# A change to a kernel

A Trainium2 kernel in raw Bass. Each change is traced through the code before it is run; then its result is given, and at the end why.

## The inputs

From the reference program:

~~~python
D_MODEL = 1024
BATCH = 1
SEQ = 512
DEPTH = 1
DEC_BATCH = 8
DEC_SEQ = 8
PAST_LEN = 1024
PAGE_SIZE = 128
HEAD_DIM = 64
N_Q_HEADS = D_MODEL // HEAD_DIM
N_KV_HEADS = 4
Q_PER_KV = N_Q_HEADS // N_KV_HEADS
ATTN_WIDTH = N_Q_HEADS * HEAD_DIM
KV_WIDTH = N_KV_HEADS * HEAD_DIM
Q_BLOCK = 128
D_INNER = 2 * D_MODEL
SSD_HEAD_DIM = 64
SSD_HEADS = D_INNER // SSD_HEAD_DIM
N_GROUPS = 4
HEADS_PER_GROUP = SSD_HEADS // N_GROUPS
D_STATE = 128
CONV_W = 4
CONV_CH = D_INNER + 2 * N_GROUPS * D_STATE
SSD_CHUNK = 128
D_FF = -(-8 * D_MODEL // (3 * 256)) * 256
EPS = 1e-6
IN_SIZES = (ATTN_WIDTH, KV_WIDTH, KV_WIDTH, D_INNER, CONV_CH, SSD_HEADS, D_MODEL, D_MODEL)
IN_WIDTH = sum(IN_SIZES)
kernel_name = "stickbreak_ssd_gated_hybrid_step"
~~~

The reference program's inputs, by name, type and shape:

~~~text
x_prompt: float32 [1, 512, 1024]
x_sample: float32 [8, 8, 1024]
cache_k: float32 [1, 80, 128, 4, 64]
cache_v: float32 [1, 80, 128, 4, 64]
page_table: int32 [8, 8]
state_ssm: float32 [1, 8, 32, 64, 128]
state_conv: float32 [1, 8, 3, 3072]
norm1_w: float32 [1, 1024]
w_in: float32 [1, 1024, 8736]
q_norm_w: float32 [1, 64]
k_norm_w: float32 [1, 64]
sb_bias: float32 [1, 16]
conv_w: float32 [1, 4, 3072]
conv_b: float32 [1, 3072]
dt_bias: float32 [1, 32]
a_log: float32 [1, 32]
d_skip: float32 [1, 32]
ssd_norm_w: float32 [1, 2048]
w_pa: float32 [1, 1024, 1024]
w_pb: float32 [1, 2048, 1024]
w_out: float32 [1, 1024, 1024]
norm2_w: float32 [1, 1024]
w_gate: float32 [1, 1024, 2816]
w_up: float32 [1, 1024, 2816]
w_down: float32 [1, 2816, 1024]
~~~

## The kernel

This version passes the check below. Parts that the changes do not touch are left out, as marked.

~~~python
from contextlib import ExitStack
import concourse.bass as bass
from concourse import mybir
F32 = mybir.dt.float32
F32R = mybir.dt.float32r
BF16 = mybir.dt.bfloat16
I32 = mybir.dt.int32
ALU = mybir.AluOpType
ACT = mybir.ActivationFunctionType
P = 128
D = 1024
KD = D // P
TP = 512
NB = 8
TD = 8
TS = NB * TD
T = TP + TS
HALF = T // 2
NC = TP // P
HD = 64
NQ = 16
NKV = 4
QG = NQ // NKV
PAGES = 8
DI = 2048
NH = 32
NG = 4
HG = NH // NG
PG = HG // 2
CH = 3072
CT = CH // P
# ... lines 32 to 38 left out
PART = 4
SEQS = NB // 2
ROWS = SEQS * TD
# ... lines 42 to 53 left out
def token_tiles():
    return [(c, P * c, P) for c in range(NC)] + [(NC, TP, TS)]
# ... lines 56 to 66 left out
def score_pieces(x):
# ... lines 68 to 70 left out
    pieces.sort(key=lambda piece: -piece[1])
    out, at = [], 0
# ... lines 73 to 96 left out
def build(nc, x_prompt, x_sample, cache_k, cache_v, page_table, state_ssm, state_conv, norm1_w, w_in,
# ... lines 98 to 123 left out
    with ExitStack() as ctx:
        def sb(name, shape, dt=F32, scope=ctx):
            return scope.enter_context(nc.sbuf_tensor(name, shape, dt))
        sems = {}
        def sem(name):
            if name not in sems:
                sems[name] = ctx.enter_context(nc.semaphore(name))
            return sems[name]
# ... lines 132 to 134 left out
        ones = sb("ones", [P, P])
        upto = sb("upto", [P, P])
        after = sb("after", [P, P])
        upto_b = sb("upto_b", [TS, TS])
# ... lines 139 to 143 left out
        PAR_N1, PAR_N2, PAR_SSD, PAR_D, PAR_Q, PAR_K = 0, 8, 16, 32, 48, 49
        pages_sb = sb("pages_sb", [1, NB * PAGES], I32)
# ... lines 146 to 155 stand in the diff
        conv_out = sb("conv_out", [P, CT, 27])
        w_raw = sb("w_raw", [P, 2, KD, P])
# ... lines 158 to 169 left out
        attn = ExitStack()
        not_before = sb("not_before", [P, P], BF16, attn)
        new_left = sb("new_left", [TD, NQ, TD], BF16, attn)
        new_right = sb("new_right", [TD, NB, TD], BF16, attn)
        pair_ones = conv_out[:, :, :].rearrange("p c k -> p (c k)")[:, 0:P]
        bias_all = sb("bias_all", [P, NQ], F32, attn)
# ... lines 176 to 182 stand in the diff
        wts_new = sb("wts_new", [P, NB, TD], F32, attn)
        q_pair = sb("q_pair", [P, NB, 2, 2 * QG * TD], F32, attn)
# ... lines 185 to 230 left out
        ssd = ExitStack()
# ... lines 232 to 242 left out
        bc_t = sb("bc_t", [P, 2, 2, T], F32, ssd)
        xs_t = sb("xs_t", [P, PG, T], F32, ssd)
        xdt = sb("xdt", [P, 5, HG, HD], F32, ssd)
        xend = sb("xend", [P, HG, HD], F32, ssd)
# ... lines 247 to 257 stand in the diff
        b_seq = sb("b_seq", [3 * ROWS, SEQS, P], F32R, ssd)
        xend_s = sb("xend_s", [3 * ROWS, 2, HG, HD], F32R, ssd)
        y_old = sb("y_old", [P, PG, TS], F32, ssd)
        y_seq = sb("y_seq", [P, P], F32, ssd)
# ... lines 262 to 270 stand in the diff
        y_rinv = decay[:, 0:5, :].rearrange("p h l -> p (h l)")[:, 0:T]
        ssd.close()
# ... lines 273 to 286 left out
        rinv2 = sb("rinv2", [P, T], F32, tail)
# ... lines 288 to 299 stand in the diff
        keys += [(w, n, j) for n in range(KD + 2) for w, j in (("ss", 0), ("ss", 1))]
# ... lines 301 to 312 stand in the diff
                if c < NC:
                    keys += [("old_t", g, b) for b in (2 * c, 2 * c + 1)]
                    keys += [(what, g, u) for u in (2 * c, 2 * c + 1) for what in ("y_seq_old", "new_state", "y_turn")]
            keys += [("state_out", g), ("y_ss", g, 0), ("y_ss", g, 1)]
            keys += [("conv_out", j) for j in range(6)] if g == NG - 1 else []
        use = {key: (n % 4, n // 4) for n, key in enumerate(keys)}
        N_USES = len(keys)
        bank_full = [sem(f"bank_full{i}") for i in range(4)]
        bank_read = [sem(f"bank_read{i}") for i in range(4)]
        def spare(key):
            return W[use[key][0]]
        def wait_full(eng, key):
            i, n = use[key]
            eng.wait_ge(bank_full[i], n + 1)
        def wait_read(eng, key):
            i, n = use[key]
            if n:
                eng.wait_ge(bank_read[i], n)
        block = ctx.enter_context(nc.Block())
        def half(base, step=0, i=0):
            return base // 2 + (step // 2) * i
        def f32(ap):
            return ap.bitcast(F32)
        def load_chunk(eng, src, c, step=0, i=0, width=P, tiles=KD, dst=None):
# ... lines 337 to 352 left out
        def wait_tile(eng, t, step=0, i=0):
            eng.wait_ge(tile_done, t + 1 + step * i)
        def wait_freed(eng, t, step=0, i=0):
            eng.wait_ge(tile_free[t % 2], half(t, step, i) + 2)
        def tile(t, rows=P):
# ... lines 358 to 401 left out
        for key in ssd_chunks:
# ... lines 403 to 405 left out
        def ssd_col(key):
            what, g, j = key
# ... lines 408 to 416 stand in the diff
            return xs_t[:, k % 4, :]
# ... lines 418 to 430 left out
        def wait_after_read(eng, key):
            i, n = use[key]
            eng.wait_ge(bank_read[i], n + 1)
# ... lines 434 to 473 left out
        def out_views(part):
            views = []
            t0 = TP + part * SEQS * TD
            for g in range(NKV):
                here = slice(g % 2 * HD, (g % 2 + 1) * HD)
                for e in range(2):
                    src = out_bank(part)[here, :].rearrange("p (b x t) -> p b x t", b=SEQS, t=TD)[:, :, QG * g + e:QG * (g + 1):2, :]
                    rows = slice(e * HD, (e + 1) * HD)
# ... lines 482 to 486 left out
        def page_of(eng, x, k):
            at = x["b"] * PAGES + x["part"] * PART + k
# ... lines 489 to 574 left out
        def _(pool):
# ... lines 576 to 578 left out
            def put(make, *args, **kwargs):
                if n_made[0]:
                    eng.wait_ge(made, n_made[0])
                n_made[0] += 1
                make(*args, **kwargs).then_inc(made, 1)
            def select(ap, op, base, pattern, cm, fill):
                put(eng.affine_select, out=ap, in_=ap, compare_op=op, fill=fill, base=base, pattern=pattern, channel_multiplier=cm)
            def rule(ap, value, conditions, fill):
                put(eng.memset, ap, value)
                for op, base, pattern, cm in conditions:
                    select(ap, op, base, pattern, cm, fill)
            ge, gt = ALU.is_ge, ALU.is_gt
# ... lines 591 to 594 left out
            rule(pair_ones[:, :], 1.0, [(ge, 0, [[-HD, 2], [0, HD]], 1), (ge, HD - 1, [[HD, 2], [0, HD]], -1)], 0.0)
            FIRST_CONST = n_made[0]
            sem_const_first.append(FIRST_CONST)
            rule(upto[:, :], 1.0, [(ge, 0, [[1, P]], -1)], 0.0)
# ... lines 599 to 605 stand in the diff
            rule(bias_pick[:, :], 1.0, [(ge, 0, [[-TD, NQ]], 1), (ge, TD - 1, [[TD, NQ]], -1)], 0.0)
            put(eng.memset, zero_col[:, :], 0.0)
            put(eng.memset, edge_new[:, :, :], 0.0)
# ... lines 609 to 619 stand in the diff
                put(eng.tensor_copy, in_seq_3[k * ROWS:(k + 1) * ROWS, :], in_seq[0:ROWS, 0:SEQS])
            sem_const_all.append(n_made[0])
            eng.dma_start(bias_all[:, :], sb_bias[0].partition_broadcast(P)).then_inc(sem("bias_in"), 16)
# ... lines 623 to 655 left out
            eng.wait_ge(sem("o_turned"), 2)
# ... lines 657 to 666 stand in the diff
                wait_freed(eng, T_PA + n)
                eng.dma_start(gated_dram[n], gate_out[:, n % 2, :]).then_inc(sem(f"gated_out{n % 2}"), 16)
# ... lines 669 to 685 left out
            def conv_tail(key):
# ... lines 687 to 691 left out
                eng.tensor_copy(conv_out[:, ct, 3:27].rearrange("p (b t) -> p b t", b=NB), seqs[:, :, TD:TD + 3]).then_inc(sem("conv_tails"), 1)
# ... lines 693 to 704 left out
            def spread_b(g, n):
                eng.tensor_tensor(b_seq[:, :, :], f32(b_hl[:, n, :]).unsqueeze(1).to_broadcast([3 * ROWS, SEQS, P]),
                                  in_seq_3[:, :].unsqueeze(2).to_broadcast([3 * ROWS, SEQS, P]), ALU.mult).then_inc(sem("b_seq_made"), 1)
# ... lines 708 to 724 stand in the diff
                conv_io(key)
            for g in range(NG):
# ... lines 727 to 732 left out
                for c in range(5):
# ... lines 734 to 740 left out
                    if g == NG - 1 and c == 1:
                        eng.wait_ge(sem("y_begun"), PG * NG)
# ... lines 743 to 752 left out
                    one, two = step_tiles(g, c)
# ... lines 754 to 771 left out
                eng.dma_start(ssm_prompt[0, 0, g * HG:(g + 1) * HG].rearrange("(j e) p n -> (e p) j n", e=2), state_out[:, :, :]).then_inc(sem("stored_prompt_state"), 16)
            for j in range(6):
                wait_after_read(eng, ("conv_out", j))
            rows = xdt[0:27].rearrange("p c h d -> p (c h d)")
# ... lines 776 to 780 left out
            eng.wait_ge(sem("stored_prompt_state"), 16 * NG)
# ... lines 782 to 803 left out
        def _(pe):
# ... lines 805 to 947 left out
            def new_values(part):
# ... lines 949 to 951 left out
                for b in range(SEQS):
                    for pair in range(2):
                        rows = slice(pair * HD, (pair + 1) * HD)
# ... lines 955 to 957 left out
            def weigh_values(x):
# ... lines 959 to 961 left out
                elif x["kind"] == "page":
# ... lines 963 to 966 left out
                    for k in range(PART):
                        n = page_number(x) + k
                        pe.wait_ge(sem(f"v_page_in{n // PART % (V_SLOTS // PART)}"), 16 * PART * (n // V_SLOTS + 1))
                        for pair in range(2):
                            rows = slice(pair * HD, (pair + 1) * HD)
# ... lines 972 to 1017 left out
            pe.sem_inc(tile_free[0], N_FILL - 1)
            for n in range(KD):
                c, t = C_PA + n, T_PA + n
                pe.wait_ge(split, c + 1)
                for k in range(KD):
                    if n == 0:
# ... lines 1024 to 1029 stand in the diff
                mask = after if c < NC else after_b
                pe.matmul(out[0:m, NH * c:NH * (c + 1)], mask[0:m, 0:m], dt_tok[0:m, c, NH:2 * NH], start=c == 0, stop=True, skip_group_check=True)
            for c in range(NC):
                pe.matmul(out[:, 256 + NH * c:256 + NH * (c + 1)], ones[:, :], dt_tok[:, c, NH:2 * NH], start=False, stop=True, skip_group_check=True)
            pe.wait_ge(sem("a_seq_made"), 1)
            for e in range(2):
# ... lines 1036 to 1048 stand in the diff
                c, t = chunk_of[key], tile_of[key]
                if 0 in slices:
# ... lines 1051 to 1053 left out
                for k in slices:
                    if key[0] == "pb":
                        n, k, last = k // PG, k % PG, PG - 1
                        cols = slice((k * 2 + n) * P, (k * 2 + n + 1) * P)
# ... lines 1058 to 1066 left out
            def by_token(g, key_after):
                pe.wait_ge(sem("conv_done"), 6 * (g + 1))
                for c, t0, m in token_tiles():
# ... lines 1070 to 1073 left out
                    mm.then_inc(bank_full[use[key][0]], 1)
# ... lines 1075 to 1081 left out
                mm.then_inc(bank_full[use[key][0]], 1)
# ... lines 1083 to 1087 left out
                mm.then_inc(bank_full[use[key][0]], 1)
                key = ("sample_bc", g)
                wait_read(pe, key)
# ... lines 1091 to 1118 stand in the diff
                    wait_read(pe, key)
                    wait_after_read(pe, ("state", g, c - 1))
                    for j in range(PG):
                        mm = pe.matmul(spare(key)[:, j * P:(j + 1) * P], state[:, j * P:(j + 1) * P],
                                       bc_t[:, g % 2, 1, c * P:(c + 1) * P], start=j == 0, stop=True, skip_group_check=True)
                    mm.then_inc(bank_full[use[key][0]], 1)
                if c < NC:
                    key = ("state", g, c)
                    wait_read(pe, key)
                    pe.wait_ge(sem("xend_made"), g * NC + c + 1)
                    pe.matmul(spare(key)[:, :], b_tok[:, c, :], xend[:, :, :].rearrange("p h d -> p (h d)")).then_inc(bank_full[use[key][0]], 1)
            def new_outputs(g, c):
                st = g * 5 + c
                m = P if c < NC else TS
                key = ("y_new", g, c)
                wait_read(pe, key)
                pe.wait_ge(sem("decay_made"), st + 1)
                for j in range(PG):
                    for e in range(2):
                        h = 2 * j + e
                        mm = pe.matmul(spare(key)[e * HD:(e + 1) * HD, j * P:j * P + m], xdt[0:m, c, h, :], decay[0:m, h, 0:m],
                                       start=j == 0, stop=True, skip_group_check=True)
                mm.then_inc(bank_full[use[key][0]], 1)
            def turn_old(g, b):
# ... lines 1143 to 1148 left out
                mm.then_inc(bank_full[use[key][0]], 1)
            def sequences(g, u):
# ... lines 1151 to 1154 left out
                at = TP + half * ROWS
# ... lines 1156 to 1158 left out
                mm.then_inc(bank_full[use[key][0]], 1)
# ... lines 1160 to 1163 left out
                pe.matmul(spare(key)[:, :], xend_s[:, half, 2 * j:2 * j + 2, :].rearrange("p h d -> p (h d)"),
                          b_seq[:, :, :].rearrange("p b n -> p (b n)")).then_inc(bank_full[use[key][0]], 1)
            def turn_y(g, u):
# ... lines 1167 to 1169 left out
                pe.transpose(spare(key)[:, 0:P], y_seq[:, :], ident[:, :]).then_inc(bank_full[use[key][0]], 1)
# ... lines 1171 to 1174 left out
            for g in range(NG):
                by_token(g, around)
# ... lines 1177 to 1189 stand in the diff
                    gemm(two, range(2, 4) if one else range(5, 6))
                    sequences(g, 2 * c)
                    gemm(two, range(4, 6) if one else range(6, 7))
                    turn_y(g, 2 * c)
                    sequences(g, 2 * c + 1)
# ... lines 1195 to 1201 stand in the diff
                for key in later:
                    gemm(key)
# ... lines 1204 to 1209 left out
                mm.then_inc(bank_full[use[key][0]], 1)
                for key in before:
                    gemm(key)
                for j in range(PG):
                    pe.wait_ge(sem("y_squared"), PG * g + j + 1)
                    for h in range(2):
# ... lines 1216 to 1219 left out
                        if j == PG - 1:
                            mm.then_inc(bank_full[use[key][0]], 1)
# ... lines 1222 to 1295 left out
        def _(act):
# ... lines 1297 to 1408 left out
            def stick(x):
# ... lines 1410 to 1419 left out
                else:
                    for piece in score_pieces(x):
                        h = 2 * x["p"] + piece["e"]
                        cols = slice(piece["at"], piece["at"] + piece["width"])
                        ins = eng.activation(beta[:, u % 4, cols], score_bank(u)[:, cols], ACT.Sigmoid, bias=bias_all[:, h:h + 1])
# ... lines 1425 to 1504 left out
                make_hi(C_PA + n + 1, after_tiles=T_PA + n)
# ... lines 1506 to 1529 stand in the diff
                eng.wait_ge(sem("conv_made"), n + 1)
# ... lines 1531 to 1566 left out
            def by_token(g):
# ... lines 1568 to 1572 left out
                eng.activation(b_tok[:, :, :].rearrange("p c n -> p (c n)"), spare(key)[:, :], ACT.Copy).then_inc(bank_read[use[key][0]], 1)
# ... lines 1574 to 1577 left out
                for n in range(2):
                    for k in (2, 1, 0):
                        ins = eng.activation(b_hl[k * ROWS:(k + 1) * ROWS, n, :], spare(key)[n * ROWS:(n + 1) * ROWS, 0:P], ACT.Copy)
                ins.then_inc(sem("b_hi_made"), 1)
            def xend_hi(g):
                eng.wait_ge(sem("xend_f_made"), g + 1)
                for n in range(2):
                    rows = xend_f[n * ROWS:(n + 1) * ROWS, :]
# ... lines 1586 to 1628 stand in the diff
                        eng.wait_ge(sem("early_z_in"), 16 * sum(k <= g for k, _ in Z_EARLY))
                        eng.activation(z_s[:, j, :], z_s[:, j, :], ACT.Silu).then_inc(sem("early_z_made"), 1)
            def sequence(g, b):
# ... lines 1632 to 1638 left out
                eng.activation(old_t[:, b % 2].rearrange("p j n -> p (j n)"), spare(key)[:, :], ACT.Copy).then_inc(bank_read[use[key][0]], 1)
            def y_rows(g, u):
# ... lines 1641 to 1643 left out
                    wait_full(eng, ("y_turn", (n - 1) // NB, (n - 1) % NB))
# ... lines 1645 to 1660 stand in the diff
                        next_hi(two)
                    for b in (2 * c, 2 * c + 1):
# ... lines 1663 to 1678 stand in the diff
                key = ("state_out", g)
                wait_full(eng, key)
                eng.wait_ge(sem("y_added"), NC * (g + 1))
                eng.activation(state_out[:, :, :].rearrange("p j n -> p (j n)"), spare(key)[:, :], ACT.Copy).then_inc(bank_read[use[key][0]], 1)
# ... lines 1683 to 1691 left out
                for h in range(2):
                    key = ("y_ss", g, h)
                    wait_full(eng, key)
                    eng.activation(y_root[:, HALVES[h]], spare(key)[:, 0:HALF], ACT.Ln, scale=1.0 / (PG * P), bias=eps_col[:, 0:1])\
                       .then_inc(bank_read[use[key][0]], 1)
# ... lines 1697 to 1700 left out
                    eng.wait_ge(sem("y_scaled"), PG * g + j + 1)
# ... lines 1702 to 1717 left out
            eng.wait_ge(sem("stored_prompt_state"), 16 * NG)
# ... lines 1719 to 1779 left out
        def _(dve):
# ... lines 1781 to 1868 left out
            def weigh(x):
# ... lines 1870 to 1887 left out
                for piece in score_pieces(x):
                    ins = later_product(x, slot, slice(piece["at"], piece["at"] + piece["width"]), piece["edge"], 1.0)
# ... lines 1890 to 1904 left out
            def outputs_lo(part):
                eng.wait_ge(sem("o_hi_made"), 2 * NKV * (part + 1))
                for src, hi, lo in out_views(part):
                    ins = eng.tensor_tensor(lo, src, f32(hi), ALU.subtract)
                ins.then_inc(sem("o_lo_made"), 1)
            def add_halves(p):
                if p:
                    eng.wait_ge(sem("pair_hi_made"), p)
                for e in range(2):
                    eng.wait_ge(sem("o_part_made"), 2 * p + e + 1)
                    rows = slice(e * HD, (e + 1) * HD)
# ... lines 1916 to 1941 left out
            for n in range(KD):
# ... lines 1943 to 1949 left out
                else:
                    eng.wait_ge(sem(f"gated_out{n % 2}"), 16 * (n // 2))
# ... lines 1952 to 1965 stand in the diff
                eng.wait_ge(sem("conv_heads"), n + 1)
# ... lines 1967 to 1970 left out
                for w in range(1, CW):
                    ins = eng.scalar_tensor_tensor(out=dst, in0=src[:, w:w + m], scalar=conv_par[:, w * CT + ct:w * CT + ct + 1],
# ... lines 1973 to 1975 left out
                ins.then_inc(sem("conv_made"), 1)
# ... lines 1977 to 1979 left out
            def empty(key):
# ... lines 1981 to 1983 left out
                elif key[0] == "pb":
                    _, g, n0 = key
                    for n in range(2):
                        wait_tile(eng, t + n)
                        dst = halves(pb_sum[:, n0 + n, :])
                        if g == 0:
                            ins = eng.tensor_copy(dst, tile(t + n))
                        else:
                            wait_freed(eng, tile_of[("pb", g - 1, n0)] + n)
                            ins = eng.tensor_tensor(dst, dst, tile(t + n), ALU.add)
# ... lines 1994 to 2000 left out
                   .then_inc(sem("xend_made"), 1)
# ... lines 2002 to 2020 left out
            def by_token(g):
# ... lines 2022 to 2033 left out
                for n in range(2):
                    ins = eng.tensor_tensor(b_hl[low, n, :], spare(key)[n * ROWS:(n + 1) * ROWS, 0:P], f32(b_hl[low, n, :]), ALU.subtract)
                ins.then_inc(sem("b_split"), 1)
                eng.tensor_tensor(cb_m[0:TS, NC, 0:TS], spare(key)[0:TS, P:P + TS], upto_b[:, :], ALU.mult).then_inc(bank_read[use[key][0]], 1)
# ... lines 2038 to 2043 left out
            def xend_lo(g):
                eng.wait_ge(sem("xend_hi_made"), g + 1)
                for n in range(2):
                    rows, other = slice(n * ROWS, (n + 1) * ROWS), slice((1 - n) * ROWS, (2 - n) * ROWS)
                    flat = [x.rearrange("p h d -> p (h d)") for x in (xend_s[other, n], f32(xend_s[rows, n]))]
                    ins = eng.tensor_tensor(flat[0], xend_f[rows, :], flat[1], ALU.subtract)
                ins.then_inc(sem("xend_s_made"), 1)
            def prepare(g, c):
# ... lines 2052 to 2073 stand in the diff
                        eng.tensor_tensor(e, e, spare(key).rearrange("p (j l) -> p j l", l=P), ALU.mult).then_inc(bank_read[use[key][0]], 1)
                        wait_after_read(eng, key)
# ... lines 2076 to 2078 left out
                    wait_full(eng, ("y_new", g, c))
                    eng.tensor_tensor(e, e, new, ALU.add).then_inc(bank_read[use[("y_new", g, c)][0]], 1)
                    wait_after_read(eng, ("y_new", g, c))
                    eng.tensor_tensor(y, y, e, ALU.add).then_inc(sem("y_added"), 1)
                if c < NC:
                    key = ("state", g, c)
                    wait_full(eng, key)
                    if c == 0:
                        if g:
                            wait_full(eng, ("state_out", g - 1))
                        eng.tensor_copy(state[:, :], spare(key)[:, :]).then_inc(bank_read[use[key][0]], 1)
# ... lines 2090 to 2095 left out
            def sequences(g, u):
# ... lines 2097 to 2099 left out
                for q in range(SEQS):
                    b = half * SEQS + q
                    ins = eng.scalar_tensor_tensor(out=old[:, u % 2, q, :], in0=old[:, u % 2, q, :], scalar=seq_decay[:, g * PG + j, b:b + 1],
                                                   in1=spare(key)[:, q * P:(q + 1) * P], op0=ALU.mult, op1=ALU.add)
                ins.then_inc(bank_read[use[key][0]], 1)
                key = ("y_turn", g, u)
                wait_full(eng, key)
                if g:
                    eng.wait_ge(sem("y_added"), NC * g)
                own = spare(key)[:, 0:SEQS * (ROWS + TD)].rearrange("p (b s) -> p b s", b=SEQS)[:, :, 0:TD]
                eng.tensor_copy(y_old[:, j, half * ROWS:(half + 1) * ROWS].rearrange("p (b t) -> p b t", b=SEQS), own)\
                   .then_inc(bank_read[use[key][0]], 1)
# ... lines 2112 to 2114 left out
            for g in range(NG):
                by_token(g)
# ... lines 2117 to 2123 stand in the diff
                            empty(one)
# ... lines 2125 to 2129 left out
                    if one and one[0] != "pb":
# ... lines 2131 to 2141 stand in the diff
                outputs(g, NC)
                for key in later:
                    slot(key)
                eng.wait_ge(sem("y_added"), NC * (g + 1))
                wait_after_read(eng, ("y_new", g, 0))
# ... lines 2147 to 2162 left out
                                             op0=ALU.mult, op1=ALU.mult).then_inc(sem("y_scaled"), 1)
                if g + 1 < NG:
                    scale_tokens(g + 1)
                for j in range(PG):
                    eng.wait_ge(sem("y_hi_made"), PG * g + j + 1)
                    high, low = y_parts(g)
                    ins = eng.tensor_tensor(low[:, j, :], y_t[:, j, :], f32(high[:, j, :]), ALU.subtract)
# ... lines 2170 to 2172 left out
            eng.wait_ge(sem("stored_prompt_state"), 16 * NG)
# ... lines 2174 to 2208 left out
            def ffn_tiles(i, first=False):
                for n in range(2):
                    c, t = C_FFN + 2 * n, T_FFN + 2 * n
                    one = bass.ds(2 * i + n, 1)
# ... lines 2213 to 2253 left out
def kernel(**inputs):
# ... lines 2255 to 2259 left out
    for name in _INS:
        a = np.ascontiguousarray(inputs[name])
        arrays[f"in_{name}"] = a
        args.append(nc.dram_tensor(f"in_{name}", a.shape, mybir.dt.from_np(a.dtype), kind="ExternalInput").ap())
    for name, shape in _OUTS:
        args.append(nc.dram_tensor(f"out_{name}", shape, F32, kind="ExternalOutput").ap())
# ... lines 2266 to 2268 left out
~~~

## The check

Each version is built for the chip and then run in the instruction-level simulator with its race detector on. The run must end, and the outputs must be finite and agree with the reference within bounds. A version can fail by a data race, a semaphore race, a deadlock, NaN or inf, wrong values, a read of memory that it has not written, or a refusal by the build. The simulator fills memory that was never written with NaN and refuses most reads of bytes that still belong to an earlier tile. The race detector takes semaphore waits and drains, with what follows from them, as order. Queue order serves between TensorE's matmuls and transposes, except in the row-tile case below; on another engine it does not order a compute instruction's write after an earlier compute instruction's read, whatever the distance. It also counts as data races, when nothing orders them, two engines on one PSUM bank and 32-partition quadrant, reads included; two matmuls from different row tiles of one tiling mode into one bank and quadrant; and two Pool instructions in which different Q7 cores both read or both write the same 16 partitions, the cores being counted from each operand's start partition. A wait on an engine's compute instruction covers its earlier compute instructions. Most reads of SBUF or PSUM bytes last written under another tensor's name are refused, padding included.

## Change 1, to the kernel above

~~~diff
--- before.py
+++ after.py
@@ -146,10 +146,6 @@
         stats = sb("stats", [P, 3, 5])
         eps_col = sb("eps_col", [P, 1])
         big_diag = sb("big_diag", [P, P], BF16)
-        past = sb("past", [P, P], BF16)
-        past_b = sb("past_b", [TS, TS], BF16)
-        group_part = sb("group_part", [P, NG, 4])
-        group_rows = sb("group_rows", [P, NG])
         dt_par = sb("dt_par", [NH, 3])
         dt_tok = sb("dt_tok", [P, 5, 2 * NH])
         conv_in = sb("conv_in", [P, CT, 24])
@@ -176,7 +172,6 @@
         bias_pick = sb("bias_pick", [P, NQ], F32, attn)
         bias_dec = sb("bias_dec", [P, 1], F32, attn)
         zero_col = sb("zero_col", [P, 1], F32, attn)
-        zeros = sb("zeros", [2 * NH, P], F32R, attn)
         edge_new = sb("edge_new", [P, NB, TD + 1], F32, attn)
         rest_new = sb("rest_new", [P, NB, TD + 1], F32, attn)
         after_new = sb("after_new", [P, NB, TD + 1], F32, attn)
@@ -247,11 +242,11 @@
         b_tok = sb("b_tok", [P, NC, P], F32, ssd)
         b_hl = sb("b_hl", [3 * ROWS, 2, P], F32R, ssd)
         cb_m = sb("cb_m", [P, 5, P], F32, ssd)
-        sum_rows = sb("sum_rows", [P, 2, HG, P], F32R, ssd)
-        sums = sb("sums", [P, T], F32R, ssd)
-        picks = sb("picks", [P, T + P + HD], F32R, ssd)
+        sum_rows = sb("sum_rows", [P, 2, HG, P], F32, ssd)
+        sums = sb("sums", [NH, T], F32, ssd)
+        sum_tok = sb("sum_tok", [P, 5, NH], F32, ssd)
         decay = sb("decay", [P, HG, P], F32, ssd)
-        e_t = sb("e_t", [P, PG, P], F32, ssd)
+        e_t = sb("e_t", [P, 2, PG, P], F32, ssd)
         state = sb("state", [P, HG * HD], F32, ssd)
         old = sb("old", [P, 2, SEQS, P], F32, ssd)
         old_t = sb("old_t", [P, 2, SEQS, P], F32, ssd)
@@ -262,9 +257,8 @@
         end_decay = sb("end_decay", [P, 5, NH], F32, ssd)
         chunk_decay = sb("chunk_decay", [P, NC, NH], F32, ssd)
         seq_decay = sb("seq_decay", [P, NH // 2, NB], F32, ssd)
-        a_signed = decay[:, 0:5, :].rearrange("p c (k h) -> p c k h", k=4)
         a_seq = conv_out[0:TS].rearrange("p c k -> p (c k)")[:, P:P + NH * NB].rearrange("p (h b) -> p h b", b=NB)
-        state_out = e_t
+        state_out = e_t[:, 0]
         conv_rows = [xdt[0:27, j].rearrange("p h d -> p (h d)") for j in range(5)] + [xend[0:27].rearrange("p h d -> p (h d)")]
         xend_f = old_t[0:TS, 1].rearrange("p j n -> p (j n)")
         y_root = old_t.rearrange("p s j n -> p (s j n)")[:, 0:T]
@@ -288,12 +282,7 @@
         y_tok = sb("y_tok", [P, 5, P], F32, tail)
         tail.close()
         gated_dram = nc.dram_tensor("gated_dram", (KD, P, T), F32, kind="Internal").ap()
-        ROW = P * (HG + 1)
-        sums_dram = nc.dram_tensor("sums_dram", (6, HG, HG * ROW), F32R, kind="Internal").ap()
-        def sums_diagonal(block):
-            return sums_dram[block].rearrange("a (h w) -> a h w", w=ROW)[:, :, 0:P]
-        def sums_matrix(block):
-            return sums_dram[block, :, 0:HG * HG * P].rearrange("a (h n) -> a h n", h=HG)
+        sums_dram = nc.dram_tensor("sums_dram", (5, NH, P), F32, kind="Internal").ap()
         gates_dram = nc.dram_tensor("gates_dram", (N_FILL, P, T), F32, kind="Internal").ap()
         keys = [("par", 0), ("par", 1), ("conv_in", 0), ("conv_in", 1)]
         keys += [("x", k, j) for k in range(KD) for j in range(2)]
@@ -301,12 +290,10 @@
         keys += [("v", n, c) for n in range(2) for c in range(5)] + [("k", c) for c in range(5)]
         keys += [("dt", 0)]
         FIRST_USES = len(keys)
-        keys += [("decays", 0), ("sums", 0), ("sums", 1)]
+        keys += [("sums", 0), ("sums", 1), ("decays", 0)]
         for g in range(NG):
             keys += [("x_tok", g, c) for c in range(5)] + [("b_tok", g), ("cb", g), ("sample_bc", g)]
             for c in range(5):
-                keys += [("seg", g, c, 0), ("seg", g, c, 1)]
-                keys += [("e", g, c)] if c else []
                 keys += [("y_chunk_old", g, c)] if 0 < c < NC else []
                 keys += [("state", g, c)] if c < NC else []
                 keys += [("y_new", g, c)]
@@ -408,9 +395,6 @@
             if what == "bc":
                 return (COL_B, COL_C)[j] + g * P
             return (COL_X if what == "x" else COL_Z) + (g * PG + j) * P
-        def last_sums(st):
-            g, c = st // 5, st % 5
-            return ("e", g, c) if c else ("seg", g, c, 1)
         def gate_b(k):
             return conv_src[:, k % 4, 0:T] if k % 4 < 2 else bc_t[:, 0, k % 4 - 2, :]
         def gated_a(k):
@@ -599,7 +583,6 @@
             rule(after[:, :], 1.0, [(gt, 0, [[-1, P]], 1)], 0.0)
             put(eng.memset, q_pair[:, :, :, :], 0.0)
             rule(big_diag[:, :], 0.0, [(ALU.not_equal, 0, [[-1, P]], 1)], BIG)
-            rule(past[:, :], 0.0, [(ge, 0, [[1, P]], -1)], 1.0)
             rule(not_before[:, :], 1.0, [(ge, 0, [[1, P]], -1)], 0.0)
             rule(new_left[:, :, :], BIG, [(ge, 0, [[0, NQ], [-1, TD]], 1)], 0.0)
             rule(new_right[:, :, :], 0.0, [(ALU.not_equal, 0, [[0, NB], [-1, TD]], 1)], 1.0)
@@ -609,11 +592,6 @@
             put(eng.memset, edge_new[:, :, TD:TD + 1], 1.0)
             put(eng.memset, rest_new[:, :, :], 0.0)
             rule(upto_b[:, :], 1.0, [(ge, 0, [[-TD, NB], [0, TD]], 1), (ge, 0, [[TD, NB], [1, TD]], -1)], 0.0)
-            rule(past_b[:, :], 0.0, [(ge, 0, [[-TD, NB], [0, TD]], 1), (ge, 0, [[TD, NB], [1, TD]], -1)], 1.0)
-            rule(group_part[:, :, :], 1.0, [(ge, 0, [[-HG, NG], [-NH, 4]], 1), (ge, HG - 1, [[HG, NG], [NH, 4]], -1)], 0.0)
-            put(eng.tensor_tensor, group_part[:, :, 0:2], group_part[:, :, 0:2], group_part[:, :, 2:4], ALU.add)
-            put(eng.tensor_tensor, group_rows[:, :], group_part[:, :, 0], group_part[:, :, 1], ALU.add)
-            put(eng.memset, f32(zeros[:, :]), 0.0)
             rule(after_b[:, :], 1.0, [(gt, 0, [[-TD, NB], [-1, TD]], 1), (ge, TD - 1, [[TD, NB], [0, TD]], -1)], 0.0)
             rule(in_seq[:, :], 1.0, [(ge, 0, [[-TD, NB]], 1), (ge, TD - 1, [[TD, NB]], -1)], 0.0)
             for k in range(3):
@@ -657,10 +635,6 @@
             wait_after_read(eng, ("dt", 0))
             eng.tensor_tensor(a_seq[:, :, :], in_seq[:, :].unsqueeze(1).to_broadcast([TS, NH, NB]),
                               dt_tok[0:TS, NC, NH:2 * NH].unsqueeze(2).to_broadcast([TS, NH, NB]), ALU.mult).then_inc(sem("a_seq_made"), 1)
-            for n in range(6):
-                eng.dma_start(sums_matrix(n), zeros[:, :].unsqueeze(1).to_broadcast([2 * NH, HG, P])).then_inc(sem("sums_cleared"), 16)
-            eng.wait_ge(sem("sums_cleared"), 16 * 6)
-            eng.dma_start(sums_diagonal(5), ones[0:2 * NH, :].bitcast(F32R)).then_inc(sem("sums_cleared"), 16)
             for n in range(2):
                 gate_back(n)
             for n in range(KD):
@@ -708,17 +682,15 @@
                 eng.wait_ge(sem("b_seq_made"), 2 * g + n + 1)
             def sums_in(st):
                 g, c = st // 5, st % 5
+                m = P if c < NC else TS
                 if st >= 2:
-                    wait_full(eng, last_sums(st - 2))
-                eng.dma_start(sum_rows[0:2 * NH, st % 2], sums_matrix(c)).then_inc(sem(f"sums_in{st % 2}"), 16)
-            eng.wait_ge(sem("sums_cleared"), 16 * 7)
-            for n in range(2):
-                eng.dma_start(sum_rows[2 * NH:4 * NH, n], sums_matrix(5)).then_inc(sem(f"sums_in{n}"), 16)
-            eng.wait_ge(sem("sums_split"), 4)
-            for c, t0, m in token_tiles():
-                eng.dma_start(sums_diagonal(c)[:, :, 0:m], sums[0:2 * NH, t0:t0 + m]).then_inc(sem("sums_out"), 16)
+                    eng.wait_ge(sem("decay_raw"), st - 1)
+                eng.dma_start(sum_rows[:, st % 2, :, 0:m], sums_dram[c, g * HG:(g + 1) * HG, 0:m].partition_broadcast(P)).then_inc(sem(f"sums_in{st % 2}"), 16)
+            eng.wait_ge(sem("sums_made"), 2)
+            eng.dma_start(sums_dram[0:NC].rearrange("c h l -> h c l"), sums[:, 0:TP].rearrange("h (c l) -> h c l", l=P)).then_inc(sem("sums_out"), 16)
+            eng.dma_start(sums_dram[NC, :, 0:TS], sums[:, TP:T]).then_inc(sem("sums_out"), 16)
             conv_io(group_inputs(0)[0])
-            eng.wait_ge(sem("sums_out"), 16 * 5)
+            eng.wait_ge(sem("sums_out"), 16 * 2)
             for st in range(2):
                 sums_in(st)
             for key in group_inputs(0)[1:]:
@@ -1024,6 +996,16 @@
                         pe.wait_ge(sem("o_split"), k + 1)
                     mm = product(pe, t, [(w_hi[:, c % 2, k, :], w_lo[:, c % 2, k, :])], [(out_hi(k), out_lo(k))], start=k == 0, stop=k == KD - 1)
                 mm.then_inc(tile_done, 1)
+            key = ("sums", 1)
+            for c, t0, m in token_tiles():
+                pe.matmul(spare(key)[0:m, TS + NH * c:TS + NH * (c + 1)], (upto if c < NC else upto_b)[0:m, 0:m], dt_tok[0:m, c, NH:2 * NH],
+                          start=c == 0, stop=True, skip_group_check=True)
+            for c, t0, m in token_tiles():
+                key = ("sums", c // NC)
+                mm = pe.matmul(spare(key)[0:NH, t0 % TP:t0 % TP + m], dt_tok[0:m, c, NH:2 * NH], (upto if c < NC else upto_b)[0:m, 0:m],
+                               start=c == 0, stop=True, skip_group_check=True)
+                if c >= NC - 1:
+                    mm.then_inc(bank_full[use[key][0]], 1)
             key = ("decays", 0)
             out = spare(key)
             for c, t0, m in token_tiles():
@@ -1036,13 +1018,6 @@
                 mm = pe.matmul(out[e * HD:(e + 1) * HD, 384:384 + NB * NH // 2], ones[0:TS, 0:HD],
                                a_seq[:, :, :].rearrange("p (j e) b -> p j e b", e=2)[:, :, e, :], start=False, stop=True, skip_group_check=True)
             mm.then_inc(bank_full[use[key][0]], 1)
-            pe.wait_ge(sem("a_signed_made"), 4)
-            for c, t0, m in token_tiles():
-                key = ("sums", c // NC)
-                mm = pe.matmul(spare(key)[:, t0 % TP:t0 % TP + m], a_signed[0:m, c].rearrange("p k h -> p (k h)"), (upto if c < NC else upto_b)[0:m, 0:m],
-                               start=c % NC == 0, stop=True, skip_group_check=True)
-                if c >= NC - 1:
-                    mm.then_inc(bank_full[use[key][0]], 1)
             def gemm(key, slices=range(KD)):
                 if key is None:
                     return
@@ -1091,28 +1066,6 @@
                 pe.transpose(spare(key)[0:TS, 0:P], b_t[:, TP:T], ident[:, :])
                 pe.matmul(spare(key)[0:TS, P:P + TS], b_t[:, TP:T], c_t[:, TP:T], start=True, stop=True,
                           skip_group_check=True).then_inc(bank_full[use[key][0]], 1)
-            def segments(g, c):
-                m, t0 = (P, c * P) if c < NC else (TS, TP)
-                st = g * 5 + c
-                mask = past if c < NC else past_b
-                rows = sum_rows[:, st % 2, :, 0:m]
-                pe.wait_ge(sem("picks_made"), g + 1)
-                pe.wait_ge(sem(f"sums_in{st % 2}"), 16 * (st // 2 + 2))
-                for q in range(2):
-                    key = ("seg", g, c, q)
-                    wait_read(pe, key)
-                    out = spare(key)[0:m, :].rearrange("p (h l) -> p h l", l=P)[:, :, 0:m]
-                    pe.matmul(out, picks[:, t0:t0 + m], rows[:, 4 * q:4 * q + 4, :], start=True, stop=True, skip_group_check=True)
-                    pe.matmul(out, big_diag[0:m, 0:m], mask[0:m, 0:m].unsqueeze(1).to_broadcast([m, 4, m]), start=False, stop=True,
-                              skip_group_check=True).then_inc(bank_full[use[key][0]], 1)
-                if c:
-                    key = ("e", g, c)
-                    wait_read(pe, key)
-                    out = spare(key).rearrange("p (j l) -> p j l", l=P)[:, :, 0:m]
-                    for e in range(2):
-                        mm = pe.matmul(out, picks[0:2 * NH, T + e * HD:T + e * HD + P], rows[0:2 * NH].rearrange("p (j e) l -> p j e l", e=2)[:, :, e, :],
-                                       start=e == 0, stop=e == 1, skip_group_check=True)
-                    mm.then_inc(bank_full[use[key][0]], 1)
             def old_and_state(g, c):
                 if 0 < c < NC:
                     key = ("y_chunk_old", g, c)
@@ -1177,13 +1130,15 @@
                 plan = ssd_plan(g)
                 for c in range(NC):
                     one, two = step_tiles(g, c)
-                    segments(g, c)
                     gemm(one, range(0, 4))
                     gemm(None if one else two, range(0, 3))
                     old_and_state(g, c)
+                    if c:
+                        new_outputs(g, c)
                     gemm(one, range(4, 8))
                     gemm(None if one else two, range(3, 4))
-                    new_outputs(g, c)
+                    if c == 0:
+                        new_outputs(g, c)
                     gemm(two, range(0, 2) if one else range(4, 5))
                     for b in (2 * c, 2 * c + 1):
                         turn_old(g, b)
@@ -1195,7 +1150,6 @@
                     gemm(two, range(6, 8) if one else range(7, 8))
                     turn_y(g, 2 * c + 1)
                 before, later = plan[NC]
-                segments(g, NC)
                 for key in before:
                     gemm(key)
                 new_outputs(g, NC)
@@ -1506,24 +1460,22 @@
             eng.preload_act_table_set("natural_log_exp_and_others")
             for e in range(2):
                 eng.wait_ge(sem(f"gated_out{e}"), 16 * (KD // 2))
-            for rows, cs in ((slice(0, P), slice(0, NC)), (slice(0, TS), slice(NC, NC + 1))):
-                n, m = cs.stop - cs.start, rows.stop
-                for k, sign in ((0, 1.0), (2, -1.0)):
-                    eng.activation(a_signed[rows, cs, k:k + 2, :], dt_tok[rows, cs, NH:2 * NH].unsqueeze(2).to_broadcast([m, n, 2, NH]), ACT.Copy,
-                                   scale=sign).then_inc(sem("a_signed_made"), 1)
+            key = ("sums", 0)
+            wait_full(eng, key)
+            eng.activation(sums[:, 0:TP], spare(key)[0:NH, :], ACT.Copy).then_inc(bank_read[use[key][0]], 1)
+            key = ("sums", 1)
+            wait_full(eng, key)
+            eng.activation(sums[:, TP:T], spare(key)[0:NH, 0:TS], ACT.Copy).then_inc(sem("sums_made"), 2)
+            eng.activation(sum_tok[:, 0:NC, :].rearrange("p c h -> p (c h)"), spare(key)[:, TS:TS + NC * NH], ACT.Copy)
+            eng.activation(sum_tok[0:TS, NC, :], spare(key)[0:TS, TS + NC * NH:TS + 5 * NH], ACT.Copy).then_inc(bank_read[use[key][0]], 1)
             key = ("decays", 0)
             wait_full(eng, key)
-            for e in range(2):
-                eng.wait_ge(sem(f"gated_out{e}"), 16 * (KD // 2))
             src = spare(key)
             eng.activation(end_decay[:, 0:NC, :].rearrange("p c h -> p (c h)"), src[:, 0:NC * NH], ACT.Exp)
             eng.activation(end_decay[0:TS, NC, :], src[0:TS, NC * NH:5 * NH], ACT.Exp)
             eng.activation(chunk_decay[:, :, :].rearrange("p c h -> p (c h)"), src[:, 256:256 + NC * NH], ACT.Exp)
             eng.activation(seq_decay[:, :, :].rearrange("p j b -> p (j b)"), src[:, 384:384 + NB * NH // 2], ACT.Exp)\
                .then_inc(bank_read[use[key][0]], 1)
-            for n, (cols, m) in enumerate(((slice(0, TP), TP), (slice(TP, T), TS))):
-                wait_full(eng, ("sums", n))
-                eng.activation(sums[:, cols], spare(("sums", n))[:, 0:m], ACT.Copy).then_inc(sem("sums_hi_made"), 1)
             def conv_silu(key):
                 n = conv_n[key]
                 dst = conv_dst(key)
@@ -1586,43 +1538,38 @@
                     for at in (n * ROWS, 2 * ROWS):
                         ins = eng.activation(xend_s[at:at + ROWS, n].rearrange("p h d -> p (h d)"), rows, ACT.Copy)
                 ins.then_inc(sem("xend_hi_made"), 1)
-            def pick_group(g):
-                if g == 0:
-                    eng.wait_ge(sem("sums_out"), 16 * 5)
-                    one = ones[0:2 * NH, :]
-                    eng.activation(sums[0:2 * NH, 0:TP].rearrange("p (c l) -> p c l", l=P), one.unsqueeze(1).to_broadcast([2 * NH, NC, P]), ACT.Copy)
-                    eng.activation(sums[0:2 * NH, TP:T], one[:, 0:TS], ACT.Copy)
-                    eng.activation(picks[0:2 * NH, T + HD:T + P], one[:, 0:HD], ACT.Copy, scale=0.0).then_inc(sem("sums_filled"), 1)
-                    eng.wait_ge(sem("sums_filled"), 1)
-                    eng.wait_ge(sem("sums_split"), 4)
-                else:
-                    wait_full(eng, ("e", g - 1, NC))
-                eng.activation(picks[:, 0:T], f32(sums[:, :]), ACT.Copy, scale=group_rows[:, g:g + 1])
+            def bounded_sums(st):
+                g, c = st // 5, st % 5
+                m = P if c < NC else TS
+                rows = sum_rows[0:m, st % 2, :, 0:m]
+                eng.wait_ge(sem(f"sums_in{st % 2}"), 16 * (st // 2 + 1))
+                wait_after_read(eng, ("sums", 1))
+                if c:
+                    eng.wait_ge(sem("e_made"), g * NC + c)
+                for h in range(HG):
+                    ins = eng.activation(rows[:, h, :], rows[:, h, :], ACT.Relu, scale=-1.0, bias=sum_tok[0:m, c, g * HG + h:g * HG + h + 1])
+                ins.then_inc(sem("sums_bounded"), 1)
+            def decays(st):
+                g, c = st // 5, st % 5
+                m = P if c < NC else TS
+                eng.wait_ge(sem("sums_bounded"), st + 1)
+                if st:
+                    wait_full(eng, ("y_new", (st - 1) // 5, (st - 1) % 5))
+                if g and c == 0:
+                    eng.wait_ge(sem("y_scaled"), PG * g)
+                eng.activation(decay[0:m, :, 0:m], sum_rows[0:m, st % 2, :, 0:m], ACT.Exp, scale=-1.0).then_inc(sem("decay_raw"), 1)
+            def e_rows(g, c):
+                st, n = g * 5 + c, g * NC + c - 1
+                m = P if c < NC else TS
+                eng.wait_ge(sem(f"sums_in{st % 2}"), 16 * (st // 2 + 1))
+                if n >= 2:
+                    eng.wait_ge(sem("y_added"), n - 1)
+                if g and c == 1:
+                    eng.wait_ge(sem("stored_prompt_state"), 16 * g)
                 for e in range(2):
-                    at = T + e * P
-                    ins = eng.activation(picks[0:2 * NH, at:at + HD], ones[0:2 * NH, 0:HD], ACT.Copy, scale=group_rows[0:2 * NH, g:g + 1])
-                ins.then_inc(sem("picks_made"), 1)
-            def segments(g, c):
-                st = g * 5 + c
-                m = P if c < NC else TS
-                for q in range(2):
-                    key = ("seg", g, c, q)
-                    wait_full(eng, key)
-                    if st:
-                        wait_full(eng, ("y_new", (st - 1) // 5, (st - 1) % 5))
-                    if g and c == 0:
-                        eng.wait_ge(sem("y_scaled"), PG * g)
-                    eng.activation(decay[0:m, 4 * q:4 * q + 4, 0:m], spare(key).rearrange("p (e l) -> p e l", l=P)[0:m, :, 0:m], ACT.Exp)\
-                       .then_inc(bank_read[use[key][0]], 1)
-                if c:
-                    key = ("e", g, c)
-                    wait_full(eng, key)
-                    if g * NC + c - 1:
-                        eng.wait_ge(sem("y_added"), g * NC + c - 1)
-                    if g and c == 1:
-                        eng.wait_ge(sem("stored_prompt_state"), 16 * g)
-                    eng.activation(e_t[:, :, 0:m], spare(key).rearrange("p (j l) -> p j l", l=P)[:, :, 0:m], ACT.Exp)\
-                       .then_inc(bank_read[use[key][0]], 1)
+                    rows = slice(e * HD, (e + 1) * HD)
+                    ins = eng.activation(e_t[rows, n % 2, :, 0:m], sum_rows[rows, st % 2].rearrange("p (j e) l -> p j e l", e=2)[:, :, e, 0:m], ACT.Exp)
+                ins.then_inc(sem("e_made"), 1)
             def early_z(g):
                 for j in range(PG):
                     if (g, j) in Z_EARLY:
@@ -1645,16 +1592,18 @@
                 eng.activation(y_seq[:, :], spare(("y_seq_old", g, u))[:, 0:P], ACT.Copy).then_inc(bank_read[use[("y_seq_old", g, u)][0]], 1)
             for key in before_groups[:-1]:
                 slot(key)
-            pick_group(0)
+            bounded_sums(0)
             slot(before_groups[-1])
             for g in range(NG):
                 by_token(g)
+                decays(g * 5)
+                e_rows(g, 1)
                 plan = ssd_plan(g)
                 for c in range(NC):
                     one, two = step_tiles(g, c)
-                    segments(g, c)
                     if c == 0:
                         xend_hi(g)
+                    bounded_sums(g * 5 + c + 1)
                     if one:
                         slot(one)
                     if two:
@@ -1663,16 +1612,18 @@
                         sequence(g, b)
                     for u in (2 * c, 2 * c + 1):
                         y_rows(g, u)
+                    decays(g * 5 + c + 1)
+                    if c + 2 <= NC:
+                        e_rows(g, c + 2)
                     if two:
                         empty(two)
                     if c == 2:
                         early_z(g)
-                segments(g, NC)
+                if g + 1 < NG:
+                    bounded_sums((g + 1) * 5)
                 before, later = plan[NC]
                 for key in before + later:
                     slot(key)
-                if g + 1 < NG:
-                    pick_group(g + 1)
                 before, later = plan[5]
                 flush()
                 eng.wait_ge(sem("conv_done"), 6 * min(g + 2, NG))
@@ -1952,14 +1903,6 @@
                 eng.tensor_tensor(halves(gate_out[:, n % 2, :]), tile(t), halves(ga_in[:, n % 2, :]), ALU.mult).then_inc(tile_free[t % 2], 1)
             for e in range(2):
                 eng.wait_ge(sem(f"gated_out{e}"), 16 * (KD // 2))
-            for n, (cols, m) in enumerate(((slice(0, TP), TP), (slice(TP, T), TS))):
-                key = ("sums", n)
-                eng.wait_ge(sem("sums_hi_made"), n + 1)
-                for at in (NH, 3 * NH):
-                    rows = slice(at, at + NH)
-                    eng.tensor_tensor(sums[rows, cols], spare(key)[rows, 0:m], f32(sums[rows, cols]), ALU.subtract).then_inc(sem("sums_split"), 1)
-                eng.wait_ge(sem("sums_split"), 2 * n + 2)
-                eng.sem_inc(bank_read[use[key][0]], 1)
             def convolve(key):
                 n, ct = conv_n[key], src_tile(key)
                 wait_freed(eng, tile_of[key])
@@ -2052,22 +1995,21 @@
                 m = P if c < NC else TS
                 if 0 < c < NC:
                     make_xend(g, c)
-                for q in range(2):
-                    wait_after_read(eng, ("seg", g, c, q))
+                eng.wait_ge(sem("decay_raw"), g * 5 + c + 1)
                 wait_after_read(eng, ("cb", g) if c < NC else ("sample_bc", g))
                 eng.tensor_tensor(decay[0:m, :, 0:m], decay[0:m, :, 0:m], cb_m[0:m, c, 0:m].unsqueeze(1).to_broadcast([m, HG, m]), ALU.mult)\
                    .then_inc(sem("decay_made"), 1)
             def outputs(g, c):
                 m, t0 = (P, c * P) if c < NC else (TS, TP)
                 new = spare(("y_new", g, c)).rearrange("p (j l) -> p j l", l=P)[:, :, 0:m]
-                e = e_t[:, :, 0:m]
+                e = e_t[:, (c - 1) % 2, :, 0:m]
                 y = y_t[:, :, t0:t0 + m]
                 eng.wait_ge(sem("y_begun"), PG * (g + 1))
                 if c == 0:
                     wait_full(eng, ("y_new", g, c))
                     eng.tensor_tensor(y, y, new, ALU.add).then_inc(bank_read[use[("y_new", g, c)][0]], 1)
                 else:
-                    wait_after_read(eng, ("e", g, c))
+                    eng.wait_ge(sem("e_made"), g * NC + c)
                     if c < NC:
                         key = ("y_chunk_old", g, c)
                         wait_full(eng, key)
@@ -2117,7 +2059,8 @@
                 plan = ssd_plan(g)
                 for c in range(NC):
                     one, two = step_tiles(g, c)
-                    prepare(g, c)
+                    if c == 0:
+                        prepare(g, c)
                     if one:
                         make_lo(chunk_of[one] + 1)
                         if one[0] == "pb":
@@ -2131,11 +2074,11 @@
                         empty(one)
                     for b in (2 * c, 2 * c + 1):
                         sequences(g, b)
+                    prepare(g, c + 1)
                     if two:
                         empty(two)
                     if g == NG - 1 and c == 2:
                         add_gated((0, 1))
-                prepare(g, NC)
                 before, later = plan[NC]
                 for key in before:
                     slot(key)
~~~

### Trace

1. Hunks in order.
- Constants: `past`, `past_b`, `group_part`, `group_rows` and `zeros` go.
- ssd scope: `picks` goes, `sum_tok` [P,5,NH] comes, `e_t` gains a slot axis, `sums` shrinks to 32 rows, `sum_rows` becomes F32. `a_signed` goes and `state_out` is `e_t[:, 0]`.
- DRAM: `sums_dram` is (5, NH, P).
- Bank keys: sums, sums, decays; `seg` and `e` are dropped.
- Pool: clearing DMAs go, `sums_in` broadcasts.
- PE: two cumulative-sum loops precede decays; `segments` goes; `new_outputs` moves for c >= 1.
- ACT: `bounded_sums`, `decays`, `e_rows`.
- DVE: the low split goes and `prepare(g, c + 1)` moves to the end of a trip.

2. Space. `picks` frees 768*4 = 3072 B; `e_t` adds 2048 and `sum_tok` 640. The constants shrink too, so nothing grows overall.

3. PSUM accumulation in bank `("sums", 1)`. The first loop writes columns 64+32c, up to 224, with `start=c == 0` at m = 128, which clears the bits of all four quadrants. The second loop writes `("sums", 0)` for c = 0..3 (start at 0) and `("sums", 1)` columns 0:64, rows 0:32, for c = 4 with start False. Would that add to stale data? Its columns were cleared and not written since; the Trainium skill's PSUM page says such a matmul overwrites. All operands start at partition 0, so the row position does not vary. `bank_full` rises at c = 3 for sums 0 and at c = 4 for sums 1, once each.

4. These banks have no `wait_read`. With `("dt", 0)` last before them, the three keys follow k2, k3 and k4, the same three slots as before in a different order. Formerly the second and third came after a wait on `a_signed_made`. Now only PE's earlier waits precede them, including `pe.wait_ge(sem("o_split"), k + 1)` through k = 7. That DVE signal comes after the attention outputs were read, and attention came after the k keys. The individual lines are left out; what is printed shows no outstanding reader.

5. Sums to DRAM. ACT copies both, and the second carries `.then_inc(sem("sums_made"), 2)`; Pool waits for 2. One increment of two is unusual, since the skill's quick reference says compute semaphores rise by 1. Whether that is a limit of the build or a habit is not stated; the wait itself can be met only by this one instruction, which covers the earlier copy. Pool then waits `16 * 2` on `sums_out`, so both stores land before any load. For c = 4 only 0:64 are stored, and only `0:m` is loaded.

6. ACT's writes to new ssd bytes that lie over attention buffers follow the wait on both `gated_out` semaphores, which follow DVE's gating and PE's products. Pool's first `sum_rows` DMA follows `sums_made`, hence the same point. `sum_tok` is read after `wait_after_read(eng, ("sums", 1))`, raised by its last writer.

7. Values. `bounded_sums` forms relu(sum_tok[s] - sum[l]), then `scale=-1.0` and Exp. For l >= s this is exp(sum_l - sum_s); for l < s it is 1. Does the lost mask matter? The sample part is multiplied by `upto_b` in `cb_m`. The prompt part's `cb_m` line is not printed; the relu at least excludes inf. Cross-sequence sample entries are zero through `upto_b`.

8. `sum_rows` in place. `e_rows(g,c)` must read raw sums before the relu. It raises `e_made` to g*4+c, and `bounded_sums` waits exactly `g * NC + c` if c. `decays(st)` waits `sums_bounded` st+1. The reload for st waits `decay_raw` st-1, which is `decays(st-2)`, after relu and e. Loads: st=0 waits 16, st=2 waits 32 on `sums_in0`; st=19 waits 160 on `sums_in1`. The next same-parity DMA is issued only after consumption.

9. `e_t` slots. n = g*4+c-1, slot n%2; `outputs` uses (c-1)%2, equal because NC is even. For n = 2, `y_added` >= 1 shows that n = 0 is consumed. For g=1, c=1, n=4: `y_added` >= 3 and `stored_prompt_state` >= 16, so slot 0, used as `state_out`, has been stored. `state_out` itself is written after `y_added` 4*(g+1).

10. `decay`. `decays(st)` waits y_new(st-1), PE's last read, and `y_scaled` 4g when c = 0 for the `y_rinv` view. DVE `prepare` waits `decay_raw` st+1 and PE waits `decay_made` st+1. Each cross-engine handoff has a wait.

11. Deadlock, g=0. Before the loop ACT does decays(0), e_rows(0,1). Trip 0: bounded(1) needs e_made 1, already done; decays(1) waits y_new(0,0); e_rows(0,2) has no y_added wait that binds (n=1). PE makes y_new(0,0) after DVE `prepare(0,0)`, which needs decays(0). Trip 1: PE `new_outputs(0,1)` needs `prepare(0,1)`, at the end of DVE trip 0, fed by decays(1). Then e_rows(0,3), n=2, waits y_added 1, from `outputs(0,1)`; its call is in omitted lines. Trip 3: decays(4), no e_rows, then bounded(5), whose load needs decays(3). At the next group e_rows(1,1) needs sums_in(6), released by decays(4), and the state DMA, released by ACT's own `state_out` copy before. No cycle shows.

12. Bank order with the dropped keys. y_chunk_old(1) reuses y_turn(0), state(1) y_seq_old(1), y_new(1) new_state(1), old_t(2) y_turn(1): all read in trip 0 by ACT or DVE. old_t(3) needs y_chunk_old(1) read by `outputs`, at the same distance as before. PE's order still matches the keys, with `new_outputs` after `old_and_state` and before `turn_old`.

13. Lost waits. DVE formerly waited `sums_hi_made`, which covered `end_decay` and `seq_decay`. Now `wait_freed(eng, tile_of[key])` in `convolve`, if raised by ACT in its later conversion steps, supplies that cover, as ACT's decays precede them; the increment line is omitted. `make_xend` runs earlier, but it already ran ahead of the `seg` waits in `prepare`, so it never leaned on them.

14. Weighing. No certain fault appears. The riskiest new access is the in-place relu on `sum_rows`, closed by the `e_made` wait and the `decay_raw` wait in `sums_in`. Residual doubt: the increment of two, the omitted prompt mask, and the early PE bank writes. The forecast is that the version passes.

Verdict before the run: it passes the check (chance of passing: 75 in 100).

### Result

The version failed with a data race.

~~~text
RaceCondition: Single-core race (core 0)
READ(b_tok) without proper synchronization with prior op WRITE(b_tok) which is Activation instruction #516, but this READ is only synchronized with Activation instructions through #514.
Prior Instruction I-12883 : ACT Activation wait:S[bank_full0]>=17 out=[dt.float32@b_tok_set:[[512, 128], [1, 512]]] in=[dt.float32@spare_bank0_set:[[512, 128], [1, 512]], 0, 1, 0] func=ActivationFunctionType.Copy  update:S[bank_read0]++1
Current Instruction I-7059 :  PE Matmult wait:S[xend_made]>=1 out=[dt.float32@spare_bank3_set:[[512, 128], [1, 512]]] in=[dt.float32@xend_set:[[512, 128], [1, 512]], dt.float32@b_tok_set:[[512, 128], [1, 128]]] start_tensor_calc=True stop_tensor_calc=True tile_size=(128, 128) tile_position=(0, 0)  update:S[bank_full3]++1
~~~

## Trying a fix

PE's `("state", g, c)` matmul reads `b_tok` with PE ordered only through Activation #514; the write is Activation #516, the `("b_tok", g)` copy, which waits `bank_full0` >= 17 and raises `bank_read0`. `xend_made` >= 1 is the matmul's own wait and does not cover that copy. Formerly the keys ran b_tok, cb, sample_bc, seg 0, seg 1; four banks put seg 1 in b_tok's bank, so its `wait_read` happened to order the copy before `old_and_state`. Dropping the `seg` keys puts state third after b_tok, in bank 3, and that `wait_read` reaches only `("x_tok", g, 4)`; y_new inherits the useful wait too late. The repair can wait for the copy's `bank_read0` count, 17 for g = 0. Placing that beside `xend_made` covers the operand in every group without changing the bank order.

~~~diff
--- before.py
+++ after.py
@@ -1080,4 +1080,5 @@
                     wait_read(pe, key)
                     pe.wait_ge(sem("xend_made"), g * NC + c + 1)
+                    wait_after_read(pe, ("b_tok", g))
                     pe.matmul(spare(key)[:, :], b_tok[:, c, :], xend[:, :, :].rearrange("p h d -> p (h d)")).then_inc(bank_full[use[key][0]], 1)
             def new_outputs(g, c):
~~~

The added wait is met only once ACT has completed the `b_tok` copy, so every state matmul is ordered after it. ACT needs only the earlier transposes for that copy, and the next bank 0 use comes later, so no cycle should form and no space changes. The run stopped in the first group, so another order once supplied by the seg or e banks may be missing in left-out lines; the printed handoffs look closed. Chance of passing: 73 in 100.

The patched version passed the check.

The pass confirms that the state product lacked order after the `b_tok` copy, and that the added wait closes no cycle; the patched version was not run on a chip. It cures the fault. The order it adds is one that the product needs, since the product reads what the copy writes. For c > 0 it repeats order PE already has from the `wait_read` of `("y_new", g, 0)`. "ACT needs only the earlier transposes" leans on left-out lines in ACT's `by_token`. No second place to mend shows.

## Why change 1 failed

The rule comes from the message: a read must be ordered after the write of its bytes, and a wait on one engine's signal supplies order after another engine's instruction only where that signal is itself ordered after the instruction. The message shows that the wait on `xend_made` did not bring that order for the `b_tok` copy. Before the change, PE's `segments(g, c)` ran first, and its second `wait_read` protected the product by the rotation of four banks alone. On a chip PE could likewise read old `b_tok` data, since the Trainium skill's architecture page calls unsynchronised access by independent engines a real hazard.

The trace in hindsight. Step 12 stopped short. What it says of the banks holds, but "Bank order with the dropped keys" tested only whether a bank's previous contents had been read before reuse, starting from trip 1. It never asked which SBUF data the removed `wait_read` calls had also ordered. Step 13 listed lost waits on DVE alone, although the removed `segments` on PE held `wait_read(pe, key)` for each seg key. No step asked what orders PE's `b_tok[:, c, :]` after ACT's copy.

Step 10's "Each cross-engine handoff has a wait" holds for `decay`, its subject, and says nothing of `b_tok`; step 14 ranked other accesses as riskiest, and its forecast was wrong. The increment of two on `sums_made` drew no objection: the patched version keeps it and passes.

To carry over. When keys are removed from a rotating list of PSUM banks, recount which earlier use each remaining `wait_read` covers, and check every SBUF operand whose reader was ordered after the write only through a wait that has gone or now covers an earlier use.
